# A change to a kernel

A Trainium2 kernel in raw Bass. Each change is traced through the code before it is run; then its result is given, and at the end why.

## The inputs

From the reference program:

~~~python
D_MODEL = 1024
BATCH = 1
SEQ = 256
DEPTH = 2
CHUNK = 64
N_A = DEPTH // 2
N_B = DEPTH - N_A
RET_HEADS = 4
RET_DK = D_MODEL // RET_HEADS
RET_DV = 2 * RET_DK
RET_V = RET_HEADS * RET_DV
MLA_HEADS = 8
QK_NOPE = 128
QK_ROPE = 64
V_HEAD = 128
Q_LORA = 256
KV_LORA = 128
Q_BLOCK = 128
N_EXPERTS = 16
N_GROUPS = 4
EXPERTS_PER_GROUP = N_EXPERTS // N_GROUPS
TOP_K = 2
D_EXPERT = 512
ROPE_THETA = 10000.0
EPS = 1e-6
kernel_name = "yoco_retention_mla_grouped_moe"
_drawn_inputs = setup_inputs
def setup_inputs(seed: int = 0) -> dict:
    key = jax.random.key(seed)
    ks = jax.random.split(key, 32)
    f32 = jnp.float32
    D = D_MODEL
    def nrm(k, shape, fan_in, mult=1.0):
        return jax.random.normal(k, shape, f32) * (mult * fan_in ** -0.5)
    def gain(k, shape):
        return 1.0 + 0.02 * jax.random.normal(k, shape, f32)
    offset = jax.random.randint(ks[2], (BATCH, 1), 0, 4096, dtype=jnp.int32)
    positions = offset + jnp.arange(SEQ, dtype=jnp.int32)[None, :]
    return {
        "x": jax.random.normal(ks[0], (BATCH, SEQ, D), f32),
        "c": jax.random.normal(ks[1], (BATCH, D), f32),
        "positions": positions,
        "w_mod": nrm(ks[3], (DEPTH, D, 6 * D), D, 0.5),
        "b_mod": 0.02 * jax.random.normal(ks[4], (DEPTH, 6 * D), f32),
        "norm_mix": gain(ks[5], (DEPTH, D)),
        "norm_ffn": gain(ks[6], (DEPTH, D)),
        "ret_w_in": nrm(ks[7], (N_A, D, 2 * D + 2 * RET_V), D),
        "ret_w_out": nrm(ks[8], (N_A, RET_V, D), RET_V),
        "w_mod_kv": nrm(ks[9], (D, 2 * D), D, 0.5),
        "b_mod_kv": 0.02 * jax.random.normal(ks[10], (2 * D,), f32),
        "norm_kv": gain(ks[11], (D,)),
        "mla_w_kv_a": nrm(ks[12], (D, KV_LORA + QK_ROPE), D),
        "mla_kv_norm": gain(ks[13], (KV_LORA,)),
        "mla_w_kv_b": nrm(ks[14], (KV_LORA, MLA_HEADS * (QK_NOPE + V_HEAD)), KV_LORA),
        "mla_w_q_a": nrm(ks[15], (N_B, D, Q_LORA), D),
        "mla_q_norm": gain(ks[16], (N_B, Q_LORA)),
        "mla_w_q_b": nrm(ks[17], (N_B, Q_LORA, MLA_HEADS * (QK_NOPE + QK_ROPE)), Q_LORA),
        "mla_w_o": nrm(ks[18], (N_B, MLA_HEADS * V_HEAD, D), MLA_HEADS * V_HEAD),
        "router_w": nrm(ks[19], (D, N_EXPERTS), D),
        "router_b": 0.01 * jax.random.normal(ks[20], (N_EXPERTS,), f32),
        "moe_w_gate": nrm(ks[21], (DEPTH, N_EXPERTS, D, D_EXPERT), D),
        "moe_w_up": nrm(ks[22], (DEPTH, N_EXPERTS, D, D_EXPERT), D),
        "moe_w_down": nrm(ks[23], (DEPTH, N_EXPERTS, D_EXPERT, D), D_EXPERT),
        "final_norm": gain(ks[24], (D,)),
    }
def setup_inputs(seed=0):
    import zlib
    import numpy as np
    out = dict(_drawn_inputs(seed))
    spreads = {}
    factors = {'b_mod_kv': 4.69,
     'norm_kv': 8.0,
     'mla_kv_norm': 8.0,
     'mla_q_norm': 8.0,
     'final_norm': 2.86}
    for name, (base, spread) in spreads.items():
        noise = np.random.default_rng([zlib.crc32(name.encode()), seed]).standard_normal(out[name].shape)
        drawn = base * np.exp(spread * noise) if base else spread * noise
        out[name] = __import__('jax').numpy.asarray(drawn.astype(out[name].dtype))
    for name, factor in factors.items():
        out[name] = (out[name] * factor).astype(out[name].dtype)
    return out
~~~

## The kernel

This version passes the check below. Parts that the changes do not touch are left out, as marked.

~~~python
from contextlib import ExitStack
import numpy as np
import concourse.bass as bass
from concourse import mybir
F32 = mybir.dt.float32
I32 = mybir.dt.int32
ALU = mybir.AluOpType
ACT = mybir.ActivationFunctionType
AX = mybir.AxisListType
P = 128
D = 1024
KT = D // P
SEQ = 256
# ... lines 14 to 19 left out
NE, NG, EG = 16, 4, 4
DE = 512
PAIRS = NE // 2
# ... lines 23 to 26 left out
RING = 6
# ... lines 28 to 103 left out
MOE_AT = [N_RET, N_RET + 6 * PAIRS - OUTSIDE + 6]
MLA_AT = N_RET + 6 * PAIRS - OUTSIDE
# ... lines 106 to 108 left out
def build_kernel(nc, t, out):
    with ExitStack() as ctx:
# ... lines 111 to 159 left out
        row_id = sb("row_id", [P, 1], I32)
        place_two = sb("place_two", [P, TT, 2])
        place = sb("place", [P, TT, NE])
        most = sb("most", [P, 2, PAIRS])
# ... lines 164 to 190 left out
        on, sg = acc[:, :, 0:512], acc[:, :, 512:1024]
# ... lines 192 to 201 left out
        hid = take(DE)
        hidT = take(DE).rearrange("p (k s) -> p k s", s=P)
        yg = take(D)
        parts = sil[:, 0:SEQ]
        pick = take(256).rearrange("p (t s) -> p t s", t=TT)
        pick_last = take(256).rearrange("p (t s) -> p t s", t=TT)
        pickT = take(256).rearrange("p (t s) -> p t s", t=TT)
        assert at[0] <= spare
        at[0] = kept
        hnT = take(2048).rearrange("p (k s) -> p k s", s=SEQ)
        oT = hnT
        small = take(14)
        smax = small[:, 0:6].rearrange("p (b n) -> p b n", b=3)
        ssum = small[:, 6:10].rearrange("p (b n) -> p b n", b=2)
        srec = small[:, 10:14].rearrange("p (b n) -> p b n", b=2)
        knT = take(2048).rearrange("p (k s) -> p k s", s=SEQ)
        vm = take(2048).rearrange("p (t n) -> p t n", t=TT)
        qnT = take(2048).rearrange("p (k s) -> p k s", s=SEQ)
        ckT = take(256)
        qaT = take(512).rearrange("p (k s) -> p k s", s=SEQ)
        krT = xnT[:].rearrange("p k s -> p (k s)").rearrange("p (g f s) -> p g f s", g=4, f=2)
        qrT = take(1024).rearrange("p (f g s) -> p f g s", f=2, g=2)
        mprod = acc[:].rearrange("p t d -> p (t d)").rearrange("p (i s) -> p i s", i=4)
        cn = take(256).rearrange("p (t n) -> p t n", t=TT)
        qn = xnT[:, 0:2, :]
        prob, probT = y[:, :, 0:384], y[:, :, 384:768]
        bank = [ctx.enter_context(nc.psum_tensor(f"bank{i}", [P, 512], F32)) for i in range(8)]
        mla_bank = bank[4:] + bank[:4]
        att_bank = [mla_bank[7], mla_bank[0], mla_bank[5]]
        ident = cst[:, C_IDENT:C_IDENT + P]
        tri = cst[:, C_TRI:C_TRI + P]
        ones = cst[:, C_ONES:C_ONES + P]
        slots0 = cst[:, C_SLOT:C_SLOT + SLOTS]
        outs = [nc.dram_tensor(f"outs{l}", (2 * SEQ, D), F32, kind="Internal").ap() for l in range(2)]
        def tok(tt):
            return slice(tt * P, (tt + 1) * P)
        def slot(i):
            return ring[:, i % RING, :]
        kr_w = slot(MLA_AT)[:, 2048:4096].rearrange("p (f k n) -> p f k n", f=2, k=KT)
        qr_w = slot(MLA_AT + 3)[:, 3072:4096].rearrange("p (f k n) -> p f k n", f=2, k=2)
        landed = [[sem(f"landed{f}_{i}") for i in range(RING)] for f in range(2)]
        spare_in = [sem(f"spare_in{i}") for i in range(2)]
        wo_used = sem("wo_used")
        gains_in, gains_turned, gcol_copied = (sem(n) for n in ("gains_in", "gains_turned", "gcol_copied"))
        x_in = [sem(f"x_in{i}") for i in range(TT)]
        small_in, pos_in, cst_in, decay_in, gb_in, fn_in, router_in = (
            sem(n) for n in ("small_in", "pos_in", "cst_in", "decay_in", "gb_in", "fn_in", "router_in"))
        raw_dve, raw_act = sem("raw_dve"), sem("raw_act")
        rows_turned, cols_copied, c_silu = (sem(n) for n in ("rows_turned", "cols_copied", "c_silu"))
        angles_ready, trig_ready = sem("angles_ready"), sem("trig_ready")
        dstep = sem("dstep")
        squares, meansq, roots, y_ready = (sem(n) for n in ("squares", "meansq", "roots", "y_ready"))
        y_turned, xn_dve, xn_act = sem("y_turned"), sem("xn_dve"), sem("xn_act")
        scales_ready, rows_copied, vecs_turned, vecs_ready = (
            sem(n) for n in ("scales_ready", "rows_copied", "vecs_turned", "vecs_ready"))
        mod_step, mod_sum, mod_folded, mod_stored = (
            sem(n) for n in ("mod_step", "mod_sum", "mod_folded", "mod_stored"))
        win_done, rope_mult, rope_done, v_copied, g_silu = (
            sem(n) for n in ("win_done", "rope_mult", "rope_done", "v_copied", "g_silu"))
        ret_scores, inner_ready, o_done, o_var, o_root, o_norm, yh_ready, yh_turned, yT_copied = (
            sem(n) for n in ("ret_scores", "inner_ready", "o_done", "o_var", "o_root", "o_norm",
                             "yh_ready", "yh_turned", "yT_copied"))
        mix_done, h_prod, h_ready = sem("mix_done"), sem("h_prod"), sem("h_ready")
        h_turned, ht_act, ht_dve, prep_ready, fixed_done, fixed_copied = (
            sem(n) for n in ("h_turned", "ht_act", "ht_dve", "prep_ready", "fixed_done", "fixed_copied"))
        rstd_ready, rt_sq, rt_root, logit_ready, counted = (
            sem(n) for n in ("rstd_ready", "rt_sq", "rt_root", "logit_ready", "counted"))
        logits, sig_ready, chosen_ready, ranked, bounds_ready = (
            sem(n) for n in ("logits", "sig_ready", "chosen_ready", "ranked", "bounds_ready"))
        stored = sem("stored")
        cpad_cleared, mod_parts = sem("cpad_cleared"), sem("mod_parts")
        wr_cleared, logit_parts, parts_copied = sem("wr_cleared"), sem("logit_parts"), sem("parts_copied")
        rope_w = sem("rope_w")
        ck_raw, kr_raw, qa_raw, lat_sq, lat_ms, lat_root, lat_norm, lat_turned, ckT_ready, qaT_ready = (
            sem(n) for n in ("ck_raw", "kr_raw", "qa_raw", "lat_sq", "lat_ms", "lat_root", "lat_norm",
                             "lat_turned", "ckT_ready", "qaT_ready"))
        kv_done, kv_act, kv_dve, qb_done, qb_act, qb_dve, kr_mult, kr_ready, qr_mult, qr_ready = (
            sem(n) for n in ("kv_done", "kv_act", "kv_dve", "qb_done", "qb_act", "qb_dve", "kr_mult",
                             "kr_ready", "qr_mult", "qr_ready"))
        att_masked, att_top = sem("att_masked"), sem("att_top")
# ... lines 282 to 288 stand in the diff
        placed, table_ready, picked_last, cleared, back_in, back_ready, held, row_none, zeroed = (
            sem(n) for n in ("placed", "table_ready", "picked_last", "cleared", "back_in", "back_ready", "held", "row_none", "zeroed"))
        class Count:
            def __init__(self, s):
                self.s, self.n = s, 0
            def step(self, eng, ins):
                self.n += 1
                ins.then_inc(self.s, 1)
                eng.wait_ge(self.s, self.n)
        block = ctx.enter_context(nc.Block())
        @block.sync
        def _(sp):
            def source(kind, n):
                if kind == "mod":
                    m, b = MODV[n // 2]
                    w = t["w_mod_kv"] if m == 2 else t["w_mod"][m]
                    if n < FIRST_MOD:
                        c = (1 - n % 2) * D + (n // 2) * 512
                        return w[:, c:c + 512].rearrange("(p k) n -> p k n", p=P)
                    return w[:, b * D:(b + 1) * D].rearrange("(p k) n -> p k n", p=P)[:, 4 * (n % 2):4 * (n % 2) + 4, :]
                if kind == "win":
                    b = WIN[n]
                    return t["ret_w_in"][0, :, b * 512:(b + 1) * 512].rearrange("(k p) n -> p k n", p=P)
                if kind == "wout":
                    return t["ret_w_out"][0, n * 512:(n + 1) * 512, :].rearrange("(p k) n -> p k n", p=P)
                if kind == "kva":
                    return t["mla_w_kv_a"].rearrange("(p k) n -> p k n", p=P)
                if kind == "qa":
                    return t["mla_w_q_a"][0].rearrange("(p k) n -> p k n", p=P)
                if kind == "kvb":
                    return t["mla_w_kv_b"].rearrange("(k p) n -> p k n", p=P)
                if kind == "qb":
                    return t["mla_w_q_b"][0].rearrange("(k p) n -> p k n", p=P)
                n = int(kind[2])
                return t["mla_w_o"][0, n * 512:(n + 1) * 512, :].rearrange("(k p) n -> p k n", p=P)
            def load(i, src, halves=(0, 1)):
                if len(src.shape) == 4:
                    dst = slot(i).rearrange("p (a k n) -> p a k n", a=2, k=2)
                    for f in halves:
                        sp.dma_start(dst[:, f], src[:, f]).then_inc(landed[f][i % RING], 16)
                    return
                k, n = src.shape[1], src.shape[2]
                dst = slot(i)[:, 0:k * n].rearrange("p (k n) -> p k n", k=k)
                for f in halves:
                    ks, ns = slice(0, k), slice(f * n // 2, (f + 1) * n // 2)
                    if k > 1:
                        ks, ns = slice(f * k // 2, (f + 1) * k // 2), slice(0, n)
                    sp.dma_start(dst[:, ks, ns], src[:, ks, ns]).then_inc(landed[f][i % RING], 16)
            def matrix(l, pair, j):
                w = t[("moe_w_gate", "moe_w_up", "moe_w_down")[j // 2]][l]
                w = w[bass.ds(pair * 2 + j % 2, 1)]
                if j < 4:
                    return w.rearrange("e (p k) n -> p (e k) n", p=P)
                return w.rearrange("e (a p k) n -> p (e a) k n", p=P, a=2)
            def released(i):
                kind, n = STREAM[i] if i < N_RET else (MLA_ITEMS[i - MLA_AT], 0)
                s, v = {"mod": (mod_sum, n + 1), "win": (win_done, 2 * n + 2), "wout": (wo_used, n + 1),
                        "kva": (kr_raw, 1), "qa": (qa_raw, 1), "kvb": (kv_done, 8), "qb": (qb_done, 6),
                        "wo0": (wo_used, 4), "wo1": (mix_done, 8)}[kind]
                if (kind, n) == ("wout", 3):
                    s, v = mix_done, 4
                sp.wait_ge(s, v)
            sp.dma_start(rows[0:1, :], t["c"]).then_inc(small_in, 16)
            sp.dma_start(rows[1:13, :], t["b_mod"].rearrange("l (r c) -> (l r) c", c=D)).then_inc(small_in, 16)
            for tt in range(TT):
                sp.dma_start(h[:, tt, :], t["x"][0, tok(tt), :]).then_inc(x_in[tt], 16)
            def first(kind, n, halves=(0, 1)):
                load(AT[(kind, n)], source(kind, n), halves)
            first("mod", 0)
            first("mod", 1)
            first("win", 0, (0,))
            first("win", 1, (0,))
            first("mod", 2)
            released(0)
            first("mod", 3)
            first("win", 2, (0,))
            for r in range(EARLY):
                first("win", r, (1,))
            for i in range(AT[("win", EARLY)], N_RET):
                kind, n = STREAM[i]
                released(i - RING)
                load(i, source(kind, n))
            for l in range(2):
# ... lines 372 to 388 left out
                def reload(i, pair, begun):
                    for f in range(2):
                        sp.wait_ge((S["gate_half"], S["gate_done"])[f], begun)
                        for j in range(2):
                            load(i + j, matrix(l, pair, j), (f,))
                    for j in range(2, 4):
                        freed(j, begun)
                        load(i + j, matrix(l, pair, j))
                    freed(4, begun)
                    for f in range(2):
                        for j in range(4, 6):
                            load(i + j, matrix(l, pair, j), (f,))
                def freed(j, begun):
                    if j == 0:
                        sp.wait_ge(S["gate_done"], begun)
                    if j == 2:
                        sp.wait_ge(S["up_done"], begun * 2)
                    if j == 4:
                        sp.wait_ge(S["down_done"], begun * 2)
                begun = sp.value_load(bounds[l][0:1, 1:2], min_val=1, max_val=ROUNDS * PAIRS * (l + 1))
                for f in range(2):
                    sp.wait_ge((S["gate_half"], S["gate_done"])[f], begun)
                    for j in (2, 3):
                        load(base + 4 + j, matrix(l, 1, j), (f,))
                sp.wait_ge(S["up_done"], begun * 2)
# ... lines 414 to 420 left out
                begun = sp.value_load(bounds[l][0:1, 2:3], min_val=1, max_val=ROUNDS * PAIRS * (l + 1))
                for f in range(2):
                    sp.wait_ge((S["gate_half"], S["gate_done"])[f], begun)
                    for j in (2, 3):
                        load(base + 8 + j, matrix(l, 2, j), (f,))
                sp.wait_ge(S["up_done"], begun * 2)
# ... lines 427 to 433 left out
                begun = sp.value_load(bounds[l][0:1, 3:4], min_val=1, max_val=ROUNDS * PAIRS * (l + 1))
# ... lines 435 to 441 left out
                with sp.Fori(4, PAIRS) as pair:
                    begun = sp.value_load(bounds[l][0:1, bass.ds(pair, 1)], min_val=1, max_val=ROUNDS * PAIRS * (l + 1))
                    reload(base + 14, pair, begun)
                if l == 0:
                    total = sp.value_load(bounds[l][0:1, PAIRS:PAIRS + 1], min_val=PAIRS, max_val=ROUNDS * PAIRS * (l + 1))
# ... lines 447 to 454 left out
        def _(pe):
            def arrived(i, extra=None, halves=(0, 1)):
                v = 16 * (i // RING + 1)
                for f in halves:
                    pe.wait_ge(landed[f][i % RING], v if extra is None else extra * 16 + v)
# ... lines 460 to 572 left out
            for r in range(EARLY, 12):
# ... lines 574 to 577 left out
                pair = (bank[0], bank[1]) if r % 2 == 0 else (bank[2], bank[3])
# ... lines 579 to 584 left out
                if r < 4:
                    for b in range(2):
                        for f in range(2):
                            c = (2 * b + f) * P
                            for k in range(KT):
                                ins = pe.matmul(pair[b][:, f * SEQ:(f + 1) * SEQ], w[:, k, c:c + P], xnT[:, k, :],
                                                start=(k == 0), stop=(k == KT - 1))
                        ins.then_inc(win_done, 1)
                else:
                    for tt in range(TT):
                        for k in range(KT):
                            ins = pe.matmul(pair[tt][:], xnT[:, k, tok(tt)], w[:, k, :],
# ... lines 597 to 666 left out
            def experts(l):
# ... lines 668 to 715 left out
                if l == 0:
                    pe.sem_inc(S["info_done"], 1)
                def rounds(pair, begin, end, here, w, last=False):
                    chosen_slots = pick_last if last else pick
                    with pe.Fori(begin, end) as u:
                        pe.wait_ge(S["picked"], u + pair + (PAIRS - 1) * l + (0 if last else 1))
                        for k in range(KT):
# ... lines 723 to 728 left out
                            if k % 4 == 3:
                                ins.then_inc(S["gathered"], 1)
# ... lines 731 to 734 left out
                        for tt in range(TT):
                            ins = pe.matmul(bank[6][:, SEQ:SEQ + 4], chosen_slots[:, tt, :], table[:, tt, :, bass.ds(pair * 2, 2)],
                                            start=(tt == 0), stop=(tt == TT - 1))
                        ins.then_inc(S["info_done"], 1)
                        here(0, 0)
                        here(1, 0)
                        pe.wait_ge(S["xg_dve"], u + 1)
                        for k in range(KT):
                            if k == KT // 2:
                                here(0, 1)
                                here(1, 1)
                                pe.wait_ge(S["xg_act"], u + 1)
# ... lines 747 to 749 left out
                            if k == KT // 2 - 1:
                                ins.then_inc(S["gate_half"], 1)
                        ins.then_inc(S["gate_done"], 1)
# ... lines 753 to 777 left out
                        up(0, range(KT)).then_inc(S["up_done"], 1)
                        up(1, range(KT // 2))
                        turn_hidden(0)
                        up(1, range(KT // 2, KT)).then_inc(S["up_done"], 1)
                        here(4, 0)
                        here(5, 0)
                        pe.wait_ge(S["info_ready"], u + 1)
# ... lines 785 to 823 left out
                def bound(at, least):
                    return pe.value_load(bounds[l][0:1, at], min_val=least, max_val=ROUNDS * PAIRS * (l + 1))
                rounds(0, bound(slice(0, 1), 0) if l else 0, bound(slice(1, 2), 1), here0, w0)
                rounds(1, bound(slice(1, 2), 1), bound(slice(2, 3), 1),
                       lambda j, f: arrived(base + 4 + j, halves=(f,)), lambda j, k: in_ring(base + 4 + j, j, k))
                rounds(2, bound(slice(2, 3), 1), bound(slice(3, 4), 1), here2, w2)
                with pe.Fori(3, PAIRS - 1) as pair:
                    begin = bound(bass.ds(pair, 1), 1)
                    end = bound(bass.ds(pair + 1, 1), 1)
                    rounds(pair, begin, end, lambda j, f: arrived(base - 4 + j, pair, (f,)),
                           lambda j, k: in_ring(base - 4 + j, j, k))
                pe.wait_ge(picked_last, 2 * l + 2)
                rounds(PAIRS - 1, bound(slice(PAIRS - 1, PAIRS), PAIRS - 1), bound(slice(PAIRS, PAIRS + 1), PAIRS),
                       lambda j, f: arrived(base - 4 + j, PAIRS - 1, (f,)), lambda j, k: in_ring(base - 4 + j, j, k), last=True)
# ... lines 838 to 911 left out
            def scores(hd):
# ... lines 913 to 915 left out
                for tt in range(TT):
                    o = b[:, 0:P] if tt == 0 else b[:, P:P + SEQ]
                    keys = slice(0, P * (tt + 1))
# ... lines 919 to 969 left out
        def _(act):
# ... lines 971 to 986 left out
            def squares_of(n):
                m = n // 2
                if m:
                    l = m - 1
                    total = act.value_load(bounds[l][0:1, PAIRS:PAIRS + 1], min_val=PAIRS, max_val=ROUNDS * PAIRS * (l + 1))
# ... lines 992 to 1058 left out
            def experts(l):
# ... lines 1060 to 1085 left out
                def round_of(u, last):
                    act.wait_ge(S["gathered"], u * 2 + 2)
# ... lines 1088 to 1092 left out
                    ins.then_inc(S["xg_act"], 1)
                    act.wait_ge(S["info_done"], u + 2)
                    act.wait_ge(S["yg_ready"], u * 2 + 2)
                    act.wait_ge(S["row_ready"], u + l + 2)
                    if last:
                        A(pickT.rearrange("p t s -> p (t s)"), bank[6][:, 0:SEQ], ACT.Copy)
                    for e in range(2):
                        r = slice(e * 64, (e + 1) * 64)
                        ins = A(info[r, :], bank[6][r, SEQ + e:SEQ + 4:2], ACT.Copy)
                    ins.then_inc(S["info_ready"], 1)
                    act.wait_ge(S["gate_done"], u + 1)
# ... lines 1104 to 1106 left out
                def bound(i, least):
                    return act.value_load(bounds[l][0:1, i:i + 1], min_val=least, max_val=ROUNDS * PAIRS * (l + 1))
                with act.Fori(bound(0, 0) if l else 0, bound(PAIRS - 1, PAIRS - 1)) as u:
                    round_of(u, False)
                with act.Fori(bound(PAIRS - 1, PAIRS - 1), bound(PAIRS, PAIRS)) as u:
# ... lines 1112 to 1138 left out
            def head_exp(hd):
# ... lines 1140 to 1143 left out
                for tt in range(TT):
                    s = slice(0, P) if tt == 0 else slice(P, P + SEQ)
# ... lines 1146 to 1166 left out
        def _(dve):
            own = Count(dstep)
            def inverse_rms(n, tt):
                one = slice(tt, tt + 1)
# ... lines 1171 to 1213 left out
            def first_scales(f):
                k = slice(4 * f, 4 * f + 4)
# ... lines 1216 to 1238 left out
            first = 6.28125
            second = float(np.float32(round((2 * np.pi - first) * 2 ** 22) / 2 ** 22))
            third = float(2 * np.pi - first - second)
            own.step(dve, dve.scalar_tensor_tensor(rem, turns, -first, ang, ALU.mult, ALU.add))
# ... lines 1243 to 1249 left out
            def mod_main(m):
# ... lines 1251 to 1254 left out
                for f in range(2):
                    dve.wait_ge(landed[f][i % RING], 16 * (i // RING + 1))
# ... lines 1257 to 1282 left out
            for m in (2, 3):
# ... lines 1284 to 1286 left out
                for k in range(KT):
                    if k % 4 == 0:
                        dve.wait_ge(landed[k // 4][i % RING], 16 * (i // RING + 1))
# ... lines 1290 to 1371 left out
            def mixed(l, banks):
                def weighted(i):
                    tt, n = i // 2, i % 2
                    s = slice(n * 512, (n + 1) * 512)
# ... lines 1376 to 1385 left out
                s = slice(512, 1024)
                dve.tensor_tensor(h[:, 1, s], h[:, 1, s], acc[:, 1, s], ALU.add).then_inc(h_ready, 1)
            def experts(l):
# ... lines 1389 to 1434 left out
                over = cmp1[0:1, 0:PAIRS * (ROUNDS - 1)].rearrange("p (g r) -> p g r", g=PAIRS)
                own.step(dve, dve.tensor_tensor(over, most[0:1, 0, :].unsqueeze(2).to_broadcast([1, PAIRS, ROUNDS - 1]),
                                                cst[0:1, C_OVER:C_OVER + ROUNDS - 1].unsqueeze(1).to_broadcast([1, PAIRS, ROUNDS - 1]), ALU.is_gt))
                own.step(dve, dve.tensor_reduce(most[0:1, 1, :], over, AX.X, ALU.add))
                own.step(dve, dve.tensor_tensor_scan(boundf[:, 1:PAIRS + 1], cst[0:1, C_ONES:C_ONES + PAIRS], most[0:1, 1, :], boundf[:, 0:1],
# ... lines 1440 to 1450 left out
                dve.tensor_tensor(pick.rearrange("p t (e s) -> p t e s", e=2), slots0.unsqueeze(1).unsqueeze(1).to_broadcast(four),
                                  place[:, :, 0:2].unsqueeze(3).to_broadcast(four), ALU.is_equal).then_inc(S["picked"], 1)
# ... lines 1453 to 1470 left out
                def round_of(u, last):
                    dve.wait_ge(S["gathered"], u * 2 + 1)
# ... lines 1473 to 1477 left out
                    ins.then_inc(S["xg_dve"], 1)
                    dve.wait_ge(S["sil_ready"], u + 1)
                    for f in range(2):
                        s = slice(f * 256, (f + 1) * 256)
                        dve.wait_ge(S["up_done"], u * 2 + f + 1)
# ... lines 1483 to 1486 left out
                    dve.wait_ge(S["info_ready"], u + 1)
                    dve.wait_ge(S["scattered"], u * 16 + 16 * (l + 1))
                    for n2 in range(2):
                        s = slice(n2 * 512, (n2 + 1) * 512)
# ... lines 1491 to 1496 left out
                def bound(i, least):
                    return dve.value_load(bounds[l][0:1, i:i + 1], min_val=least, max_val=ROUNDS * PAIRS * (l + 1))
                with dve.Fori(bound(0, 0) if l else 0, bound(PAIRS - 1, PAIRS - 1)) as u:
                    round_of(u, False)
                with dve.Fori(bound(PAIRS - 1, PAIRS - 1), bound(PAIRS, PAIRS)) as u:
                    round_of(u, True)
                if l == 0:
                    own.step(dve, dve.tensor_copy(boundf[:, 0:1], boundf[:, PAIRS:PAIRS + 1]))
# ... lines 1505 to 1526 left out
                dve.tensor_scalar(qaT[:, j, :], mla_bank[0][:, j * SEQ:(j + 1) * SEQ], lat_gain[:, 1 + j:2 + j], None, ALU.mult).then_inc(qaT_ready, 1)
            for b in (2, 4):
                dve.wait_ge(kv_done, b)
                dve.tensor_copy(knT[:, 2 * (b - 1):2 * b, :], mla_bank[b][:].rearrange("p (k s) -> p k s", k=2)).then_inc(kv_dve, 1)
            for b in (1, 3):
                dve.wait_ge(kv_done, 4 + b + 1)
                dve.tensor_copy(vm[:, b // 2, 512:1024], mla_bank[(5, 6, 7, 0)[b]][:]).then_inc(kv_dve, 1)
            dve.wait_ge(kr_ready, 5)
            for f in range(2):
                dve.wait_ge(qb_done, 1 + f)
                for i in range(2):
                    w = trig[:, 1, i:i + 1, :].to_broadcast([P, 2, SEQ])
                    dve.tensor_tensor(mprod[:, 2 * f + i, :].rearrange("p (f s) -> p f s", f=2),
                                      mla_bank[5 + f][:].rearrange("p (f s) -> p f s", f=2), w, ALU.mult).then_inc(qr_mult, 1)
            for b in (2, 4):
                dve.wait_ge(qb_done, 2 + b)
                dve.tensor_copy(qnT[:, 2 * (b - 1):2 * b, :], mla_bank[b][:].rearrange("p (k s) -> p k s", k=2)).then_inc(qb_dve, 1)
            def head_max(hd):
                b = att_bank[hd % 3]
                m = smax[:, hd % 3, :]
                dve.wait_ge(att_score, hd + 1)
                if hd >= 3:
                    dve.wait_ge(att_exp, 2 * (hd - 2))
                for s in (slice(CH, P), slice(P + 3 * CH, P + 4 * CH)):
                    dve.tensor_scalar(b[0:CH, s], b[0:CH, s], -3e38, None, ALU.add).then_inc(att_masked, 1)
                for tt, s in enumerate((slice(0, P), slice(P, P + SEQ))):
                    dve.wait_ge(att_masked, 2 * hd + tt + 1)
                    dve.tensor_reduce(m[:, tt:tt + 1], b[:, s], AX.X, ALU.max).then_inc(att_top, 1)
                dve.wait_ge(att_top, 2 * hd + 2)
                dve.tensor_scalar(m, m, -SOFT, None, ALU.mult).then_inc(att_max, 1)
            def head_scale(hd):
                dve.wait_ge(att_exp, 2 * (hd + 1))
                own.step(dve, dve.reciprocal(srec[:, hd % 2, :], ssum[:, hd % 2, :]))
                for tt, s in enumerate((slice(0, P), slice(P, P + SEQ))):
                    dve.tensor_scalar(prob[:, hd % 2, s], prob[:, hd % 2, s], srec[:, hd % 2, tt:tt + 1], None,
                                      ALU.mult).then_inc(att_prob, 1)
            head_max(0)
            head_max(1)
            for hd in range(MH):
                head_scale(hd)
                if hd + 2 < MH:
                    head_max(hd + 2)
            mixed(1, (1, 2, 3, 4))
            experts(1)
            dve.wait_ge(fn_in, 16)
            for tt in range(TT):
                inverse_rms(4, tt)
                dve.scalar_tensor_tensor(acc[:, tt, :], h[:, tt, :], rstd[:, tt:tt + 1], gate[:, 0, :],
                                         ALU.mult, ALU.mult).then_inc(h_ready, 1)
        @block.gpsimd
        def _(pool):
            pool.memset(cpad[:].rearrange("p k n -> p (k n)"), 0.0).then_inc(cpad_cleared, 1)
            pool.memset(wr[:].rearrange("p k n -> p (k n)"), 0.0).then_inc(wr_cleared, 1)
            for n in range(8):
                pool.wait_ge(rope_mult, n + 1)
                r, b = n // 2, n % 2
                dst = (qT, kT)[r % 2]
                k = 4 * (r // 2) + 2 * b
                pool.tensor_tensor(dst[:, k, :], prod[:, 0, 0:SEQ], prod[:, 1, SEQ:2 * SEQ], ALU.subtract)
                pool.tensor_tensor(dst[:, k + 1, :], prod[:, 1, 0:SEQ], prod[:, 0, SEQ:2 * SEQ], ALU.add).then_inc(rope_done, 1)
            def into_h(s):
                for i in range(3):
                    tt, n = i // 2, i % 2
                    c = slice(n * 512, (n + 1) * 512)
                    pool.wait_ge(h_prod, 4 * s + i + 1)
                    pool.tensor_tensor(h[:, tt, c], h[:, tt, c], acc[:, tt, c], ALU.add).then_inc(h_ready, 1)
            def router_rows(l):
                for tt in range(TT):
                    pool.wait_ge(rstd_ready, 3 * l + 1 + 2 * tt)
                    pool.tensor_scalar(y[:, tt, :].rearrange("p (k j) -> p j k", k=KT), h[:, tt, :].rearrange("p (j k) -> p j k", k=KT),
                                       rstd[:, tt:tt + 1], None, ALU.mult).then_inc(y_ready, 1)
            def experts(l):
                def hold(s, value):
                    pool.wait_ge(s, value)
                    pool.sem_inc(held, 1)
                def pick_of(dst, slots, places):
                    for tt in range(TT):
                        for e in range(2):
                            ins = pool.tensor_scalar(dst[:, tt, e * SLOTS:(e + 1) * SLOTS], slots,
                                                     places[:, tt, e:e + 1], None, ALU.is_equal)
# ... lines 1607 to 1613 stand in the diff
                    hold(S["info_done"], u + 2)
                    hold(S["slots_ready"], PAIRS * l + pair + u + 1)
                    pool.tensor_scalar(slot_id[:], slot_id[:], float(SLOTS), None, ALU.add).then_inc(S["slots_ready"], 1)
                    hold(S["slots_ready"], PAIRS * l + pair + u + 2)
                    pick_of(pick, slot_id[:], place_two).then_inc(S["picked"], 1)
                    hold(S["picked"], (PAIRS - 1) * l + pair + u + 2)
                def rows_out(u):
# ... lines 1621 to 1627 stand in the diff
                pool.tensor_scalar(row_id[:], ones[:, 0:1], float(NO_ROW), None, ALU.mult).then_inc(S["row_ready"], 1)
                if l == 0:
                    pool.memset(yg, 0.0).then_inc(S["row_ready"], 1)
                pool.memset(part[:, 0, :], 0.0).then_inc(zeroed, 1)
                pool.wait_ge(bounds_ready, l + 1)
                pool.wait_ge(placed, l + 1)
                pool.tensor_copy(slot_id[:], slots0)
                pool.tensor_copy(place_two[:], place[:, :, 0:2]).then_inc(S["slots_ready"], 1)
                pick_of(pick_last, slots0, place[:, :, NE - 2:NE]).then_inc(picked_last, 1)
                pool.tensor_scalar(slot_last[:], slots0, float(SLOTS), None, ALU.add).then_inc(picked_last, 1)
# ... lines 1638 to 1646 stand in the diff
                    next_slots(u, 0)
                with pool.Fori(1, PAIRS - 1) as pair:
                    begin = bound(bass.ds(pair, 1), 1)
                    end = bound(bass.ds(pair + 1, 1), 1)
                    pool.tensor_copy(slot_id[:], slots0)
                    pool.tensor_copy(place_two[:], place[:, :, bass.ds(pair * 2, 2)]).then_inc(S["slots_ready"], 1)
                    hold(S["slots_ready"], PAIRS * l + pair + begin + 1)
                    pick_of(pick, slot_id[:], place_two).then_inc(S["picked"], 1)
                    hold(S["picked"], (PAIRS - 1) * l + pair + begin + 1)
                    with pool.Fori(begin, end) as u:
                        rows_out(u)
                        row_ids(u)
# ... lines 1659 to 1664 stand in the diff
                    pool.dma_start(h[:], outs[l].rearrange("(t p f) n -> f p t n", p=P, f=2)[f], accum_op=ALU.add).then_inc(back_in, 16)
                    pool.wait_ge(back_in, 32 * l + 16 * (f + 1))
                with pool.Fori(bound(slice(PAIRS - 1, PAIRS), PAIRS - 1), bound(slice(PAIRS, PAIRS + 1), PAIRS)) as u:
                    hold(S["info_done"], u + 2)
                    pick_of(pick_last, slot_last[:], place[:, :, NE - 2:NE]).then_inc(S["picked"], 1)
                    hold(S["picked"], (PAIRS - 1) * l + PAIRS - 1 + u + 1)
                    pool.tensor_scalar(slot_last[:], slot_last[:], float(SLOTS), None, ALU.add).then_inc(S["slots_ready"], 1)
                    hold(S["slots_ready"], PAIRS * l + PAIRS - 1 + u + 1)
                    pool.sem_inc(S["row_ready"], 1)
                    scatter(part[:, 0, :], row_id[:, 0:1], S["scattered"])
                    hold(S["scattered"], u * 16 + 16 * (l + 2))
                pool.sem_inc(S["slots_ready"], 1)
            into_h(0)
            router_rows(0)
            experts(0)
            kva = slot(MLA_AT)[:, 0:KT * 192].rearrange("p (k n) -> p k n", k=KT)
            for f in range(2):
                pool.wait_ge(landed[f][MLA_AT % RING], 16 * (MLA_AT // RING + 1))
            for f in range(2):
                src = kva[:, :, KVL + f * HALF:KVL + (f + 1) * HALF]
                pool.tensor_copy(kr_w[:, f].rearrange("p k (c n) -> p k c n", c=4),
                                 src.unsqueeze(2).to_broadcast([P, KT, 4, HALF])).then_inc(rope_w, 1)
            qb = slot(MLA_AT + 3)[:, 0:3072].rearrange("p (k h n) -> p k h n", k=2, h=MH)
            for f in range(2):
                pool.wait_ge(landed[f][(MLA_AT + 3) % RING], 16 * ((MLA_AT + 3) // RING + 1))
            for f in range(2):
                pool.tensor_copy(qr_w[:, f].rearrange("p k (h n) -> p k h n", h=MH),
                                 qb[:, :, :, NOPE + f * HALF:NOPE + (f + 1) * HALF]).then_inc(rope_w, 1)
            pool.wait_ge(kr_mult, 2)
            pool.wait_ge(lat_turned, 2)
            pool.memset(xnT[:].rearrange("p k s -> p (k s)"), 0.0).then_inc(kr_ready, 1)
            pool.wait_ge(kr_ready, 1)
            for g in range(4):
                q = slice(32 * g, 32 * g + 32)
                pool.tensor_tensor(krT[q, g, 0, :], mprod[q, 0, 0:SEQ], mprod[q, 1, SEQ:2 * SEQ], ALU.subtract)
                pool.tensor_tensor(krT[q, g, 1, :], mprod[q, 1, 0:SEQ], mprod[q, 0, SEQ:2 * SEQ], ALU.add).then_inc(kr_ready, 1)
            pool.wait_ge(qr_mult, 4)
            pool.tensor_tensor(qrT[:, 0, :, :].rearrange("p g s -> p (g s)"), mprod[:, 0, :], mprod[:, 3, :], ALU.subtract).then_inc(qr_ready, 1)
            pool.tensor_tensor(qrT[:, 1, :, :].rearrange("p g s -> p (g s)"), mprod[:, 1, :], mprod[:, 2, :], ALU.add).then_inc(qr_ready, 1)
            into_h(1)
            router_rows(1)
            experts(1)
_INS = ["x", "c", "positions", "w_mod", "b_mod", "norm_mix", "norm_ffn", "ret_w_in", "ret_w_out", "w_mod_kv",
        "b_mod_kv", "norm_kv", "mla_w_kv_a", "mla_kv_norm", "mla_w_kv_b", "mla_w_q_a", "mla_q_norm", "mla_w_q_b",
        "mla_w_o", "router_w", "router_b", "moe_w_gate", "moe_w_up", "moe_w_down", "final_norm"]
def kernel(**inputs):
    import concourse.bacc as bacc
    from concourse.bass_utils import run_bass_kernel_spmd as run
    nc = bacc.Bacc("TRN2", target_bir_lowering=False, num_devices=1, dynamic_dma_scratch_size=1024)
    arrays = {"constants": constants()}
    arrays.update({name: np.ascontiguousarray(inputs[name]) for name in _INS})
    args = {name: nc.dram_tensor(f"in_{name}", a.shape, mybir.dt.from_np(a.dtype), kind="ExternalInput").ap()
            for name, a in arrays.items()}
    out = nc.dram_tensor("out", (1, SEQ, D), F32, kind="ExternalOutput").ap()
    build_kernel(nc, args, out)
    r = run(nc, [{f"in_{name}": a for name, a in arrays.items()}], core_ids=[0])
    return r.results[0]["out"]
~~~

## The check

Each version is built for the chip and then run in the instruction-level simulator with its race detector on. The run must end, and the outputs must be finite and agree with the reference within bounds. A version can fail by a data race, a semaphore race, a deadlock, NaN or inf, wrong values, a read of memory that it has not written, or a refusal by the build. The simulator fills memory that was never written with NaN and refuses most reads of bytes that still belong to an earlier tile.

## Change 1, to the kernel above

~~~diff
--- before.py
+++ after.py
@@ -282,7 +282,7 @@
         att_score, att_max, att_exp, att_prob, prob_turned, probT_ready, att_o, oT_ready = (
             sem(n) for n in ("att_score", "att_max", "att_exp", "att_prob", "prob_turned",
                              "probT_ready", "att_o", "oT_ready"))
-        MOE = ["slots_ready", "picked", "info_done", "info_ready", "row_ready", "scattered", "gathered", "xg_dve", "xg_act", "gate_half", "gate_done", "up_done",
+        MOE = ["slots_ready", "picked", "info_done", "info_ready", "row_ready", "scattered", "issued", "gathered", "xg_dve", "xg_act", "gate_half", "gate_done", "up_done",
                "sil_ready", "hid_ready", "hid_turned", "hidT_act", "hidT_dve", "down_done", "yg_ready",
                "comb_done", "h_added"]
         S = {n: sem(n) for n in MOE}
@@ -1607,7 +1607,7 @@
                     return ins
                 def scatter(src, ids, landed):
                     pool.indirect_dma_start(out=outs[l], out_offset=bass.IndirectOffsetOnAxis(ap=ids, axis=0), in_=src,
-                                            in_offset=None, bounds_check=2 * SEQ - 1, oob_is_err=False).then_inc(landed, 16)
+                                            in_offset=None, bounds_check=2 * SEQ - 1, oob_is_err=False, engine_sem=S["issued"]).then_inc(landed, 16)
                 def bound(at, least):
                     return pool.value_load(bounds[l][0:1, at], min_val=least, max_val=ROUNDS * PAIRS * (l + 1))
                 def next_slots(u, pair):
@@ -1621,7 +1621,8 @@
                     hold(S["row_ready"], u + l + 2)
                     hold(S["yg_ready"], u * 2 + 2)
                     scatter(yg, row_id[:, 0:1], S["scattered"])
-                    hold(S["scattered"], u * 16 + 16 * (l + 1))
+                    hold(S["issued"], u + 5 * (l + 1))
+                    pool.wait_ge(cleared, 64 * (l + 1))
                 def row_ids(u):
                     hold(S["info_ready"], u + 1)
                     pool.tensor_scalar(row_id[:], info[:, 0:1], float(NO_ROW), None, ALU.add).then_inc(S["row_ready"], 1)
@@ -1638,9 +1639,14 @@
                 pool.wait_ge(picked_last, 2 * l + 2)
                 pool.wait_ge(back_ready, l + 1)
                 pool.wait_ge(zeroed, l + 1)
+                def issue_done(j):
+                    if l:
+                        hold(S["issued"], bound(slice(0, 1), PAIRS) + 5 + j)
+                    else:
+                        pool.wait_ge(S["issued"], j)
                 for j in range(2 * TT):
                     scatter(part[:, 0, :], back_id[:, j // 2, j % 2:j % 2 + 1], cleared)
-                    pool.wait_ge(cleared, 64 * l + 16 * (j + 1))
+                    issue_done(j + 1)
                 with pool.Fori(bound(slice(0, 1), 0) if l else 0, bound(slice(1, 2), 1)) as u:
                     rows_out(u)
                     row_ids(u)
@@ -1659,6 +1665,7 @@
                         next_slots(u, pair)
                 first = bound(slice(PAIRS - 1, PAIRS), PAIRS - 1)
                 rows_out(first)
+                hold(S["scattered"], first * 16 + 16 * (l + 1))
                 pool.tensor_scalar(row_id[:], ones[:, 0:1], float(NO_ROW), None, ALU.mult).then_inc(row_none, 1)
                 pool.wait_ge(row_none, l + 1)
                 for f in range(2):
~~~

### Trace

1. The diff, in its order.
   - Hunk 1 adds the name `issued` to `MOE`, so one more semaphore `S["issued"]`.
   - Hunk 2 gives every `scatter` the argument `engine_sem=S["issued"]`; the landed semaphore still takes 16.
   - Hunk 3, in `rows_out(u)`, replaces `hold(S["scattered"], u*16+16*(l+1))` with `hold(S["issued"], u + 5*(l+1))` and `pool.wait_ge(cleared, 64*(l+1))`.
   - Hunk 4 makes the four clearing scatters wait on `issued` through `issue_done` and no longer on `cleared`.
   - Hunk 5 adds `hold(S["scattered"], first*16+16*(l+1))` after `rows_out(first)`.

2. Does the count of `issued` fit layer 0? The scatters are four clears, one per `rows_out`, and one per round of the last loop. `issue_done(1..4)` waits 1, 2, 3, 4. `rows_out(0)` makes the fifth, and the hold asks 0+5 = 5. `rows_out(1)` makes the sixth and asks 6. With `first` = 7, `rows_out(7)` makes number 12 and asks 12. If the last loop runs u = 7 only, one more scatter gives 13. In general the total after layer 0 is 4 + first + 1 + (T − first) = T + 5. This assumes one count per scatter.

3. Layer 1 begins at `bounds[1][0]`, which is T, since DVE copies `boundf[:, PAIRS]` to `boundf[:, 0]`. Clear j brings `issued` to T + 5 + j + 1. `issue_done(j+1)` waits `bound(slice(0,1), PAIRS) + 5 + (j+1)`, the same number. `rows_out(T)` makes T + 10 and asks u + 10. The bound is loaded after `pool.wait_ge(bounds_ready, l + 1)`, so it is the right value; its least value of 8 holds, with at least one round per pair. The counts agree, so no wait is short and none starves.

4. Does `scattered` still fit? Before DVE's round u the scatters landed are u + 1 in layer 0, and DVE waits `u*16 + 16*(l+1)`. In layer 1, T + 1 came from layer 0, so `rows_out(T)` gives T + 2, times 16, which is u*16 + 32. Hunk 5 asks first*16 + 16*(l+1), again exact. The last loop's `u*16 + 16*(l+2)` is untouched and matches.

5. Can DVE overwrite `yg` while the scatter still reads it, now that Pool no longer waits for landing? DVE itself has `dve.wait_ge(S["scattered"], u * 16 + 16 * (l + 1))` directly before the loop whose results raise `yg_ready`. The source is held by that line, independent of Pool's removed wait.

6. Can two scatters counted on `scattered` be in flight together, which the Trainium skill's DMA page warns makes a partial count meaningless? `rows_out(u+1)` first does `hold(S["yg_ready"], u*2+4)`. Those increments come from DVE's round u, after its wait for scatter u's full count. So scatter u+1 is issued after scatter u has landed. In the last stretch the explicit holds keep the same order.

7. Can `row_id` be rewritten under the scatter? `row_ids(u)` follows with `pool.tensor_scalar(row_id[:], info[:, 0:1], ...)`, while the rows may still be moving. The skill's DMA page says software-generated descriptors are written by Q7 cores, so the index values are turned into addresses on Pool before data moves. `engine_sem` is the completion of that Pool step, by its name and use, and `hold(S["issued"], u+5)` stands between. The exact moment at which the builder fires it is not shown; on the reading above the rewrite is ordered.

8. The clears: four scatters read `part[:, 0, :]` and write `outs[l]` at rows `back_id[:, j//2, j%2]`, now up to four in flight. Do they meet in DRAM? Each addresses its own column of `back_id`, and the read-back `(t p f) n -> f p t n` gives one row for each token and f, 512 rows for 4 × 128 indices. The lines that fill `back_id` are left out; its in-bounds values, as the return rows for a token and choice, are distinct. The writes are then disjoint rows. A detector that took the whole of `outs[l]` for each would object; the printed lines do not show it doing so.

9. Is the shared `cleared` sound with four in flight? Only the full 64*(l+1) is waited for now. No intermediate count is used, and layer 1's clears start after 64 was seen. All four must land before 64 is reached, so that reading of the sum is safe.

10. The wait on `cleared` stands after the scatter in `rows_out`. Does the first scatter of a layer write rows that a clear may zero later? At the layer's start `row_id` is set to `float(NO_ROW)`, and `row_ids` has not run. With `bounds_check=2*SEQ - 1, oob_is_err=False` every index is dropped, taking `NO_ROW` as above 511, as its use implies. The first scatter carrying real rows is the next one, after `cleared` reached 64*(l+1). In layer 1 the same memset-like line runs again before the clears.

11. Is `part` overwritten while clears still read it? The last loop scatters from `part[:, 0, :]` again during its rounds, so the zero rows are meant to stand through all rounds. The only printed write is the memset, guarded by `zeroed`. Its other users are in left-out lines.

12. The read-back: `pool.dma_start(h[:], outs[l]..., accum_op=ALU.add)` needs all rows landed. Hunk 5's hold covers the scatter of `first`; earlier ones landed by step 6, and clears by step 10. `row_id` being reset afterwards is also after that hold. This is the place where the removed wait would have bitten, and it has been put back.

13. Deadlock? Pool's new wait on `cleared` depends only on DMAs already issued. `issued` depends on Pool's own earlier instruction. DVE's wait on `scattered` depends on a scatter that Pool issues before any wait on DVE's current round. No cycle appears. One more semaphore is small growth.

14. Weighing: counts agree in both layers, and each removed wait has a substitute. The riskiest access is the rewrite of `row_id` after issue, closed by `hold(S["issued"], u + 5 * (l + 1))`; next come the overlapping clears, which rest on disjoint rows. A pass is expected, with a data race on `outs[l]` or `row_id` as the main alternative.

Verdict before the run: it passes the check (chance of passing: 70 in 100).

### Result

The version failed with a data race.

~~~text
RaceCondition: Single-core race (core 0)
WRITE(row_id) without proper synchronization with prior op READ(row_id) that updates scattered to 16, but this WRITE only waited on scattered >= 0.
Prior Instruction I-4886 :  PL DMACopy out=[dt.float32@outs0_set:[[1024, 512], [1, 1024]]] in=[dt.float32@arena_set+3584:[[11520, 128], [1, 1024]], dt.int32@row_id_set:[[1, 128], [1, 1]], R[Pool_val_511_4884]] queue=qPoolDynamic mode=Copy oob_is_err=False cce_op=AluOpType.bypass single_packet=False ant_dge_precooked=False  update:S[scattered]+=16 update:S[issued]++1
Current Instruction I-4896 :  PL TensorScalarPtr out=[dt.int32@row_id_set:[[1, 128], [1, 1]]] in=[dt.float32@info_set:[[2, 128], [1, 1]], 1024] op0=AluOpType.add reverse0=False op1=AluOpType.bypass reverse1=False apply_transpose=False is_tensor_scalar_addr=False is_scalar_tensor_tensor=False is_tensor_tensor_scan=False negate_second_output=False  update:S[row_ready]++1
~~~

## Why change 1 failed

Another version passed the same check. Against the failing version:

~~~diff
--- before.py
+++ after.py
@@ -1622,8 +1622,9 @@
                     hold(S["yg_ready"], u * 2 + 2)
                     scatter(yg, row_id[:, 0:1], S["scattered"])
                     hold(S["issued"], u + 5 * (l + 1))
+                def row_ids(u):
                     pool.wait_ge(cleared, 64 * (l + 1))
-                def row_ids(u):
+                    hold(S["scattered"], u * 16 + 16 * (l + 1))
                     hold(S["info_ready"], u + 1)
                     pool.tensor_scalar(row_id[:], info[:, 0:1], float(NO_ROW), None, ALU.add).then_inc(S["row_ready"], 1)
                 pool.tensor_scalar(row_id[:], ones[:, 0:1], float(NO_ROW), None, ALU.mult).then_inc(S["row_ready"], 1)
@@ -1649,8 +1650,8 @@
                     issue_done(j + 1)
                 with pool.Fori(bound(slice(0, 1), 0) if l else 0, bound(slice(1, 2), 1)) as u:
                     rows_out(u)
+                    next_slots(u, 0)
                     row_ids(u)
-                    next_slots(u, 0)
                 with pool.Fori(1, PAIRS - 1) as pair:
                     begin = bound(bass.ds(pair, 1), 1)
                     end = bound(bass.ds(pair + 1, 1), 1)
@@ -1661,8 +1662,8 @@
                     hold(S["picked"], (PAIRS - 1) * l + pair + begin + 1)
                     with pool.Fori(begin, end) as u:
                         rows_out(u)
+                        next_slots(u, pair)
                         row_ids(u)
-                        next_slots(u, pair)
                 first = bound(slice(PAIRS - 1, PAIRS), PAIRS - 1)
                 rows_out(first)
                 hold(S["scattered"], first * 16 + 16 * (l + 1))
~~~

The rule comes from the message: the checker counts `row_id`, the index operand of the scatter, as read until the DMA's completion semaphore `scattered` reaches its count. `issued`, raised by the same instruction, does not release it.

The pair is I-4886, `scatter(yg, row_id[:, 0:1], S["scattered"])`, and I-4896, `pool.tensor_scalar(row_id[:], info[:, 0:1], ...)` in `row_ids`. On the first trip, u = 0 and l = 0, Pool passes `hold(S["issued"], u + 5 * (l + 1))` at 5 and `pool.wait_ge(cleared, 64 * (l + 1))` at 64. Its `info_ready` wait does not depend on this landing, because DVE takes `info_ready` before its own wait on `scattered`. So the write stands at `scattered >= 0` and needs 16. Before the change, `hold(S["scattered"], u * 16 + 16 * (l + 1))` in `rows_out` gave exactly that.

The repair puts that line into `row_ids`, ahead of the write. It is a wait on the full count, a true order and no silencing.

Chip harm is unclear. The Trainium skill's DMA page says Q7 cores build the descriptors before an SDMA engine moves bytes, which favours an early index read. It does not say when an indirect scatter finishes with its indices or what `engine_sem` certifies. Not run on a chip.

The trace in hindsight. Step 7 went wrong. It reached the exact pair and closed it with "on the reading above the rewrite is ordered", taking `issued` as the end of the index read from "its name and use", while admitting that the moment it fires is not shown. Step 14 rested the pass on that line. The printed code offered a test: the passing kernel held `scattered` between scatter and rewrite, `scatter` names `ids` as an operand of a DMA completing on `landed`, and nothing between them in the new order waits for landing.

Step 12 calls the read-back the place where the removed wait would have bitten; `row_ids` was another, and it was not given back.

The counts in steps 2 to 4 hold: 5 on the first trip, T + 10 in layer 1, u*16 + 32 for `scattered`. The second worry, four clears in flight on `outs[l]`, is not the fault: the passing version still waits only on `issued` between them, and the simulator accepted it.

To carry over. When a wait for an indirect DMA's completion is replaced by a wait for its issue, list every operand it reads, the index tile included, and find a wait on the completion semaphore or an explicit drain on Pool before each one's next write; the rows it writes need the same before their next use.
